# A change to a kernel

A Trainium2 kernel in Tile. Each change is traced through the code before it is run; then its result is given, and at the end why.

## The inputs

From the reference program:

~~~python
D_MODEL = 2048
BATCH = 1
SEQ = 512
DEPTH = 1
N_META = 16
EPS = 1e-6
D_MIX = D_MODEL
GLA_WIDTH = D_MIX // 4
GLA_HEADS = 4
GLA_DV = GLA_WIDTH // GLA_HEADS
GLA_DK = GLA_DV // 2
GLA_RANK = 16
GLA_TAU = 16.0
GLA_CHUNK = 64
DIFF_WIDTH = D_MIX // 4
DIFF_HEADS = 4
DIFF_DV = DIFF_WIDTH // DIFF_HEADS
DIFF_DQK = DIFF_DV // 2
Q_BLOCK = 128
N_BUCKETS = 32
MAX_DISTANCE = 128
SSD_WIDTH = D_MIX // 2
SSD_HEADDIM = 64
SSD_HEADS = SSD_WIDTH // SSD_HEADDIM
SSD_GROUPS = 2
SSD_STATE = 128
SSD_CONV = 5
SSD_CHUNK = 128
SSD_CONV_DIM = SSD_WIDTH + 2 * SSD_GROUPS * SSD_STATE
IN_SIZES = (
    GLA_HEADS * GLA_DK, GLA_HEADS * GLA_DK, GLA_WIDTH, GLA_WIDTH, 2 * GLA_RANK,
    2 * DIFF_HEADS * DIFF_DQK, 2 * DIFF_HEADS * DIFF_DQK, DIFF_WIDTH, DIFF_WIDTH,
    SSD_WIDTH, SSD_CONV_DIM, 2 * SSD_HEADS,
)
IN_TOTAL = sum(IN_SIZES)
kernel_name = 'hybrid_gla_diffattn_ssd_encoder'
_first_inputs = setup_inputs
_narrow_inputs = setup_inputs
~~~

The reference program's inputs, by name, type and shape:

~~~text
x: float32 [1, 512, 2048]
meta_tokens: float32 [16, 2048]
rel_bias: float32 [32, 4]
final_norm_w: float32 [2048]
norm_w: float32 [1, 2048]
w_in: float32 [1, 2048, 6208]
w_out: float32 [1, 2048, 2048]
gla_wa2: float32 [1, 2, 16, 256]
gla_ba: float32 [1, 2, 256]
gla_norm_w: float32 [1, 128]
diff_lambda: float32 [1, 4, 64]
diff_norm_w: float32 [1, 128]
conv_w: float32 [1, 5, 1536]
conv_b: float32 [1, 1536]
ssd_A_log: float32 [1, 2, 16]
ssd_dt_bias: float32 [1, 2, 16]
ssd_D: float32 [1, 16]
ssd_norm_w: float32 [1, 1024]
~~~

## The kernel

This version passes the check below.

~~~python
from contextlib import ExitStack
import math
import concourse.bass as bass
import concourse.tile as tile
from concourse import mybir
from concourse._compat import with_exitstack
F32 = mybir.dt.float32
F32R = mybir.dt.float32r
U32 = mybir.dt.uint32
AF = mybir.ActivationFunctionType
ALU = mybir.AluOpType
AX = mybir.AxisListType
PSUM = bass.MemoryType.PSUM
DRAM = bass.MemoryType.DRAM
P = 128
NM = 16
S = 512
L = NM + S
HA = NM + 2 * P
HB = L - HA
HL = L // 2
D = 2048
KT = D // P
EPS = 1e-6
NC = 4
C_GQ, C_GK, C_GV, C_GG, C_CODE = 0, 256, 512, 1024, 1536
C_DQ, C_DK, C_DV, C_DG = 1568, 2080, 2592, 3104
C_Z, C_X, C_B, C_C, C_DT = 3616, 4640, 5664, 5920, 6176
NTAB = 1040
LAMBDA_INIT = 0.8 - 0.6 * math.exp(-0.3 * 0)
M_ID, M_LE, M_GE, M_ONE, M_DU, M_GT, M_LT, M_LEC, M_GEC = range(9)
def mm(nc, out, lhsT, rhs, start=True, stop=True):
    nc.tensor.matmul(out, lhsT=lhsT, rhs=rhs, start=start, stop=stop)
@with_exitstack
def encoder_kernel(ctx, tc, x, meta, rel_bias, final_norm_w, norm_w, w_in, w_out, gla_wa2, gla_ba,
                   gla_norm_w, diff_lambda, diff_norm_w, conv_w, conv_b, A_log, dt_bias, ssd_D,
                   ssd_norm_w, masks, umask, onehot, pick, out):
    nc = tc.nc
    ctx.enter_context(nc.allow_low_precision(reason="operands split exactly into two float32r parts"))
    ctx.enter_context(nc.allow_non_contiguous_dma(reason="small parameter rows"))
    const = ctx.enter_context(tc.tile_pool(name="const", bufs=1))
    upool = ctx.enter_context(tc.tile_pool(name="upool", bufs=1))
    wpool = ctx.enter_context(tc.tile_pool(name="wpool", bufs=2))
    wk = ctx.enter_context(tc.tile_pool(name="wk", bufs=1))
    small = ctx.enter_context(tc.tile_pool(name="small", bufs=4))
    dram = ctx.enter_context(tc.tile_pool(name="dram", bufs=1, space=DRAM))
    ps_m = ctx.enter_context(tc.tile_pool(name="ps_m", bufs=4, space=PSUM))
    ps_b = ctx.enter_context(tc.tile_pool(name="ps_b", bufs=4, space=PSUM))
    def pm():
        return ps_m.tile([P, 512], F32, name="pm", tag="pm")
    def pb():
        return ps_b.tile([P, 512], F32, name="pb", tag="pb")
    BUFS = {"ya": 12, "o": 8, "st": 12, "ev": 4, "w": 8}
    def slot(tag, shape=None, dt=F32, name=None):
        return wk.tile(shape or [P, 532], dt, name=name or tag, tag=tag, bufs=BUFS[tag])
    def cpy(out, in_, **kw):
        nc.scalar.activation(out, in_, AF.Copy, **kw)
    tt = nc.vector.tensor_tensor
    ts_ = nc.vector.tensor_scalar
    stt = nc.vector.scalar_tensor_tensor
    gtt = nc.gpsimd.tensor_tensor
    xv = x.rearrange("b (t p) d -> (b t) p d", p=P)
    xt = {}
    def load_x(t):
        for j in range(4):
            xt[t, j] = slot("ya" if t < 2 else "o", [P, 512], name="xt")
            nc.sync.dma_start(xt[t, j], xv[t][:, j * 512:(j + 1) * 512])
    warm = const.tile([P, 1], F32, name="warm")
    nc.vector.memset(warm, 0.0)
    nc.scalar.activation(warm, warm, AF.Exp)
    for i in range(2):
        mt = wpool.tile([P, 1024], F32, name="mt", tag="whi" if i else "wlo")
        nc.sync.dma_start(mt[0:NM], meta[:, i * 1024:(i + 1) * 1024])
        for j in range(2):
            xt[4, 2 * i + j] = mt[:, j * 512:(j + 1) * 512]
    load_x(0)
    mtile = const.tile([P, 5, P], F32, name="masks")
    nc.sync.dma_start(mtile[:, M_ID], masks[M_ID])
    ident = mtile[:, M_ID, :]
    load_x(1)
    vecs = slot("st", [92, P], name="vecs")
    nc.sync.dma_start(vecs[0:16], norm_w.rearrange("o (k p) -> (o k) p", p=P))
    nc.sync.dma_start(vecs[16:76], conv_w.rearrange("o k (j p) -> (o k j) p", p=P))
    nc.sync.dma_start(vecs[76:88], conv_b.rearrange("o (j p) -> (o j) p", p=P))
    nc.sync.dma_start(vecs[88:92].rearrange("h (z k) -> h z k", z=2),
                        gla_ba.rearrange("o z (h k) -> (o h) z k", h=4))
    mhalf = const.tile([P, 8], F32, name="mhalf")
    nc.gpsimd.memset(mhalf, -0.5)
    def rstd(ss, n, cols, rows=P):
        v = small.tile([P, 8], F32, name="rs_v", tag="rs_v")
        r = small.tile([P, 8], F32, name="rs_r", tag="rs_r")
        ts_(v[0:rows, 0:cols], ss, 1.0 / n, EPS, ALU.mult, ALU.add)
        gtt(r[0:rows, 0:cols], v[0:rows, 0:cols], mhalf[0:rows, 0:cols], ALU.pow)
        return r
    def wtile(shape, dt, name, tag):
        if tag is None:
            return wpool.tile(shape, dt, name=name, tag=name)
        return slot(tag, shape, dt, name=name)
    def wsplit(parts, shape, raw_tag=None, tag=None):
        raw = wtile(shape, F32, "wraw", raw_tag)
        for dst, src in parts(raw):
            nc.sync.dma_start(dst, src)
        hi = wtile(shape, F32R, "whi", tag)
        lo = wtile(shape, F32R, "wlo", tag)
        with tc.high_priority():
            cpy(hi, raw)
            tt(lo, raw, hi.bitcast(F32), ALU.subtract)
        return hi, lo
    win = w_in.rearrange("o (k p) c -> p (o k) c", p=P)
    wout = w_out.rearrange("o (k p) c -> p (o k) c", p=P)
    def t1_weights(c0, nk, tag):
        out_ = []
        for k0 in range(0, KT, 8):
            raw = wpool.tile([P, 8, P], F32, name="wraw")
            nc.sync.dma_start(raw, win[:, k0:k0 + 8, c0:c0 + P])
            for i in range(0, 8, nk):
                hi = slot(tag, [P, nk, P], F32R, name="whi")
                lo = slot(tag, [P, nk, P], F32R, name="wlo")
                cpy(hi, raw[:, i:i + nk])
                tt(lo, raw[:, i:i + nk], hi.bitcast(F32), ALU.subtract)
                out_.append((hi, lo))
        return out_
    def t1_half(acc, ws, hf):
        nk = KT // len(ws)
        o, us = (acc[0][:, 0:HA], slice(0, HA)) if hf == 0 else (acc[1][:, 0:HB], slice(HA, L))
        for k in range(KT):
            hi, lo = ws[k // nk]
            for n, (wt, ur) in enumerate(((hi, uh[k]), (hi, ul[k]), (lo, uh[k]))):
                mm(nc, o, wt[:, k % nk, :], ur[:, us], k == 0 and n == 0, k == KT - 1 and n == 2)
    def t1(cols, tokens=True):
        acc = (pm(), pm()) if tokens else (pm(),)
        for kc in range(2):
            ks = slice(kc * 8, kc * 8 + 8)
            c0 = cols[0][0]
            hi, lo = wsplit(lambda raw: [(raw, win[:, ks, c0:c0 + P])], [P, 8, P])
            for kk in range(8):
                k = kc * 8 + kk
                for n, (wt, ur) in enumerate(((hi, uh[k]), (hi, ul[k]), (lo, uh[k]))):
                    first = k == 0 and n == 0
                    last = k == KT - 1 and n == 2
                    if tokens:
                        mm(nc, acc[0][:, 0:HA], wt[:, kk, :], ur[:, 0:HA], first, last)
                        mm(nc, acc[1][:, 0:HB], wt[:, kk, :], ur[:, HA:L], first, last)
                    else:
                        mm(nc, acc[0], wt[:, kk, :], ur[:, NM:L], first, last)
        return acc if tokens else acc[0]
    def take(dst, acc, rows=slice(0, P), **kw):
        cpy(dst[rows, 0:HA], acc[0][rows, 0:HA], **kw)
        cpy(dst[rows, HA:L], acc[1][rows, 0:HB], **kw)
    def t2(src, c0, ah, al, off, order=tuple(range(KT)), nk=2):
        acc = [pm() for _ in range(NC)]
        for n in range(0, KT, nk):
            k0 = order[n]
            hi, lo = wsplit(lambda raw: [(raw, src[:, k0:k0 + nk, c0:c0 + 512])], [P, nk, 512])
            for t in range(NC):
                ts = slice(off + t * P, off + (t + 1) * P)
                for kk in range(nk):
                    k = k0 + kk
                    first = n == 0 and kk == 0
                    last = n == KT - nk and kk == nk - 1
                    mm(nc, acc[t], ah[k][:, ts], hi[:, kk, :], first, False)
                    mm(nc, acc[t], ah[k][:, ts], lo[:, kk, :], False, False)
                    mm(nc, acc[t], al[k][:, ts], hi[:, kk, :], False, last)
        return acc
    def v4(ap):
        return ap.rearrange("p (a b) -> p a b", a=4)
    uh = [upool.tile([P, L], F32R, name=f"uh{k}", tag=f"uh{k}") for k in range(KT)]
    ul = [upool.tile([P, L], F32R, name=f"ul{k}", tag=f"ul{k}") for k in range(KT)]
    b_w = t1_weights(C_B, 4, "st")
    comb_w = []
    for k0 in (0, 8):
        raw = slot("ev", [P, 8, 64], name="wraw")
        for i, c0 in enumerate((C_CODE, C_DT)):
            nc.sync.dma_start(raw[:, :, 32 * i:32 * i + 32], win[:, k0:k0 + 8, c0:c0 + 32])
        w_ = wpool.tile([P, 8, P], F32R, name="whi")
        cpy(w_[:, :, 0:64], raw)
        tt(w_[:, :, 64:P], raw, w_[:, :, 0:64].bitcast(F32), ALU.subtract)
        comb_w.append(w_)
    load_x(2)
    load_x(3)
    def comb_half(acc, hf):
        o, us = (acc[0][:, 0:HA], slice(0, HA)) if hf == 0 else (acc[1][:, 0:HB], slice(HA, L))
        for k in range(KT):
            for n, ur in enumerate((uh[k], ul[k])):
                mm(nc, o, comb_w[k // 8][:, k % 8, :], ur[:, us], k == 0 and n == 0, k == KT - 1 and n == 1)
    vt = const.tile([P, 92], F32, name="vt")
    pv = pb()
    nc.tensor.transpose(pv[:, 0:92], vecs, ident[0:92, 0:92])
    nc.vector.tensor_copy(vt, pv[:, 0:92])
    nw = vt[:, 0:16]
    gba = vt[:, 88:92]
    def normalize(t):
        rows = NM if t == 4 else P
        ss = small.tile([P, 1], F32, name="ss")
        ssq = small.tile([P, 5], F32, name="ssq", bufs=5)
        nc.gpsimd.memset(ssq[:, 4:5], EPS)
        for j in range(4):
            scr = slot("w")
            if j < (2 if t < 2 else 3):
                nc.scalar.activation(scr[0:rows, 0:512], xt[t, j][0:rows], AF.Square, scale=D ** -0.5,
                                     accum_out=ssq[0:rows, j:j + 1])
            else:
                nc.vector.tensor_tensor_reduce(scr[0:rows, 0:512], xt[t, j][0:rows], xt[t, j][0:rows], 1.0 / D, 0.0,
                                               ALU.mult, ALU.add, ssq[0:rows, j:j + 1])
        nc.vector.tensor_reduce(ss[0:rows], ssq[0:rows], AX.X, ALU.add)
        r = small.tile([P, 1], F32, name="r")
        gtt(r[0:rows], ss[0:rows], mhalf[0:rows, 0:1], ALU.pow)
        for j in range(4):
            if j == 3:
                cpy(xt[t, j][0:rows], xt[t, j][0:rows], scale=r[0:rows, 0:1])
            else:
                ts_(xt[t, j][0:rows], xt[t, j][0:rows], r[0:rows, 0:1], None, ALU.mult)
    def features(parts, us):
        for k in range(KT):
            pt = pb()
            n = 0
            for t in parts:
                rows = NM if t == 4 else P
                nc.tensor.transpose(pt[:, n:n + rows], xt[t, k // 4][0:rows, (k % 4) * P:(k % 4 + 1) * P],
                                    ident[0:rows, 0:rows])
                n += rows
            cpy(uh[k][:, us], pt[:, 0:n], scale=nw[:, k:k + 1])
            stt(ul[k][:, us], pt[:, 0:n], nw[:, k:k + 1], uh[k][:, us].bitcast(F32), ALU.mult, ALU.subtract)
    for t in (4, 0, 1):
        normalize(t)
    features((4, 0, 1), slice(0, HA))
    comb_ps, b_ps = (pm(), pm()), (pm(), pm())
    t1_half(b_ps, b_w, 0)
    comb_half(comb_ps, 0)
    for t in (2, 3):
        normalize(t)
    features((2, 3), slice(HA, L))
    t1_half(b_ps, b_w, 1)
    comb_half(comb_ps, 1)
    ut = const.tile([P, P], U32, name="umask")
    nc.sync.dma_start(ut, umask)
    row32 = const.tile([P, 80], F32, name="row32")
    nc.sync.dma_start(row32[:, 0:32], dt_bias.rearrange("o z h -> o (z h)").broadcast_to([P, 32]))
    nc.sync.dma_start(row32[:, 32:64], A_log.rearrange("o z h -> o (z h)").broadcast_to([P, 32]))
    nc.sync.dma_start(row32[:, 64:80], ssd_D.broadcast_to([P, 16]))
    gn = const.tile([P, 2, P], F32, name="gn")
    nc.sync.dma_start(gn[:, 0], gla_norm_w.broadcast_to([P, P]))
    nc.sync.dma_start(gn[:, 1], diff_norm_w.broadcast_to([P, P]))
    ts_(gn[:, 0], gn[:, 0], 0.5, None, ALU.mult)
    ts_(gn[:, 1], gn[:, 1], 1.0 - LAMBDA_INIT, 0.5, ALU.mult, ALU.mult)
    nc.sync.dma_start(mtile[:, 1:5], masks[1:5].rearrange("m p q -> p m q"))
    mstr = slot("w", [P, 4, P], name="mstr")
    nc.sync.dma_start(mstr, masks[5:9].rearrange("m p q -> p m q"))
    pks = slot("w", [P, 32], name="pks")
    nc.sync.dma_start(pks, pick.rearrange("p z h -> p (z h)"))
    pkr = const.tile([P, 32], F32R, name="pkr")
    cpy(pkr, pks)
    cwx = const.tile([P, 5, 8], F32, name="cwx")
    cwb = const.tile([P, 5, 4], F32, name="cwb")
    cvv = vt[:, 16:76].rearrange("p (k j) -> p k j", j=12)
    cbb = const.tile([P, 12], F32, name="cbb")
    ts_(cwx, cvv[:, :, 0:8], 0.25, None, ALU.mult)
    ts_(cwb, cvv[:, :, 8:12], 0.5, None, ALU.mult)
    ts_(cbb[:, 0:8], vt[:, 76:84], 0.25, None, ALU.mult)
    ts_(cbb[:, 8:12], vt[:, 84:88], 0.5, None, ALU.mult)
    comb = const.tile([P, L], F32, name="comb")
    for acc, us, n in ((comb_ps[0], slice(0, HA), HA), (comb_ps[1], slice(HA, L), HB)):
        cpy(comb[0:64, us], acc[64:P, 0:n])
        tt(comb[0:64, us], acc[0:64, 0:n], comb[0:64, us], ALU.add)
    ptd = pb()
    for c in range(NC):
        nc.tensor.transpose(ptd[:, c * P:c * P + 64], comb[0:64, NM + c * P:NM + (c + 1) * P], ident[0:64, 0:64])
    ptm = pb()
    nc.tensor.transpose(ptm[0:NM, 0:64], comb[0:64, 0:NM], ident[0:64, 0:64])
    dts = slot("w", [P, 3, 5, 32], name="dts")
    dtx, sp_e, sp_u = dts[:, 0], dts[:, 1], dts[:, 2]
    nc.gpsimd.memset(dtx, 0.0)
    tt(dtx[:, 0:4], v4(ptd)[:, :, 32:64], row32[:, None, 0:32].broadcast_to([P, 4, 32]), ALU.add)
    tt(dtx[0:NM, 4], ptm[0:NM, 32:64], row32[0:NM, 0:32], ALU.add)
    sp_l = slot("w", [P, 5, 32], name="sp_l")
    dtt = const.tile([P, 5, 32], F32, name="dtt")
    nc.scalar.activation(sp_e, dtx, AF.Abs)
    nc.scalar.activation(sp_e, sp_e, AF.Exp, scale=-1.0)
    ts_(sp_u, sp_e, 1.0, None, ALU.add)
    nc.scalar.activation(sp_l, sp_u, AF.Ln)
    stt(sp_e, sp_u, -1.0, sp_e, ALU.add, ALU.subtract)
    nc.scalar.activation(sp_u, sp_l, AF.Exp, scale=-1.0)
    tt(sp_e, sp_e, sp_u, ALU.mult)
    tt(sp_l, sp_l, sp_e, ALU.subtract)
    stt(dtt, dtx, 0.0, sp_l, ALU.max, ALU.add)
    ea = const.tile([P, 32], F32, name="ea")
    nc.scalar.activation(ea, row32[:, 32:64], AF.Exp)
    at = const.tile([P, 5, 32], F32, name="at")
    stt(at, dtt, -1.0, ea[:, None, :].broadcast_to([P, 5, 32]), ALU.mult, ALU.mult)
    pd = pb()
    for j, (m, z) in enumerate(((M_GT, 0), (M_LE, 0), (M_LT, 1), (M_GE, 1), (M_ONE, 0), (M_ONE, 1))):
        mm(nc, pd[:, j * 64:(j + 1) * 64], mstr[:, m - M_GT] if m >= M_GT else mtile[:, m, :],
           at[:, 0:4, z * 16:z * 16 + 16])
    mm(nc, pd[0:NM, 384:400], mstr[0:NM, 0, 0:NM], at[0:NM, 4, 0:16])
    dec = const.tile([P, 6, 4, 16], F32, name="dec")
    nc.scalar.activation(dec.rearrange("p a b c -> p (a b c)"), pd[:, 0:384], AF.Exp)
    Xs = const.tile([P, 2, 4, 16], F32, name="Xs")
    px = pb()
    for z in range(2):
        mm(nc, px[:, z * 64:(z + 1) * 64], mstr[:, 2 + z], at[:, 0:4, z * 16:z * 16 + 16])
    ts_(Xs[:, 0].rearrange("p c h -> p (c h)"), px[:, 0:64], -1.0, None, ALU.mult)
    nc.vector.tensor_copy(Xs[:, 1].rearrange("p c h -> p (c h)"), px[:, 64:128])
    Xr = slot("w", [P, S], F32R, name="Xr")
    for z in range(2):
        px = pb()
        for c in range(NC):
            mm(nc, px[0:32, c * P:(c + 1) * P], at[:, c, :], mstr[:, 2 + z])
        zs = slice(32 * z, 32 * z + 32)
        cpy(Xr[zs], px[0:32])
        tt(Xr[64 + 32 * z:96 + 32 * z], px[0:32], Xr[zs].bitcast(F32), ALU.subtract)
    xem = const.tile([NM, 16], F32, name="xem")
    nc.scalar.activation(xem, pd[0:NM, 384:400], AF.Exp)
    tt(xem, xem, dtt[0:NM, 4, 0:16], ALU.mult)
    xef = const.tile([P, 2, 4, 16], F32, name="xef")
    tt(xef[:, 0], dtt[:, 0:4, 0:16], dec[:, 0], ALU.mult)
    tt(xef[:, 1], dtt[:, 0:4, 16:32], dec[:, 2], ALU.mult)
    dtd = const.tile([P, 4, 16], F32, name="dtd")
    tt(dtd, dtt[:, 0:4, 0:16], dtt[:, 0:4, 16:32], ALU.subtract)
    def conv_tile(j, tag, cps=None):
        if cps is None:
            cps = t1([(C_X + j * P, P, 0)])
        xp = slot("ev", name="xp")
        nc.gpsimd.memset(xp[:, 0:2], 0.0)
        nc.gpsimd.memset(xp[:, 530:532], 0.0)
        take(xp[:, 2:530], cps)
        cw = cwx[:, :, j] if j < 8 else cwb[:, :, j - 8]
        acc = slot(tag, [P, L], name="acc")
        ts_(acc, xp[:, 0:L], cw[:, 0:1], cbb[:, j:j + 1], ALU.mult, ALU.add)
        for k in range(1, 5):
            stt(acc, xp[:, k:k + L], cw[:, k:k + 1], acc, ALU.mult, ALU.add)
        th = slot("ev", [P, L], name="th")
        nc.scalar.activation(th, acc, AF.Tanh, scale=2.0 if j < 8 else 1.0)
        stt(acc, th, 1.0, acc, ALU.add, ALU.mult)
        return acc
    def hb(ap):
        return ap[:, :, None].broadcast_to([ap.shape[0], ap.shape[1], 64])
    def h3(ap):
        return ap.rearrange("p (h d) -> p h d", d=64)
    def bc(ap):
        return ap[:, :, None].broadcast_to([P, 4, P])
    scd = const.tile([P, 2, NC], F32, name="scd")
    dfac = const.tile([P, NC, 16], F32, name="dfac")
    yacc = {}
    def ssd_decay(g):
        em = []
        for h in range(g * 8, g * 8 + 8):
            dtm = slot("w", [P, 4, P], name="dtm")
            gtt(dtm, mtile[:, None, M_LE, :].broadcast_to([P, 4, P]), bc(dtd[:, :, h]), ALU.mult)
            gtt(dtm, dtm, bc(dtt[:, 0:4, 16 + h]), ALU.add)
            sg = slot("w", [P, 4, P], name="sg")
            for z in range(2):
                px = pb()
                mm(nc, px, pkr[:, z * 16 + h:z * 16 + h + 1].broadcast_to([P, P]), Xr)
                for c in range(NC):
                    if z == 0:
                        nc.scalar.activation(sg[:, c], px[:, c * P:(c + 1) * P], AF.Identity, bias=Xs[:, 0, c, h:h + 1])
                    else:
                        stt(sg[:, c], px[:, c * P:(c + 1) * P], Xs[:, 1, c, h:h + 1], sg[:, c], ALU.subtract, ALU.min)
            m = slot("ya", [P, 4, P], name="m")
            nc.scalar.activation(m, sg, AF.Exp)
            tt(m, m, dtm, ALU.mult)
            em.append(m)
        return em
    def halves(src, hi, lo):
        cpy(hi, src)
        tt(lo, src, hi.bitcast(F32), ALU.subtract)
    def mm3(out, a, b):
        mm(nc, out, a[0], b[0], True, False)
        mm(nc, out, a[0], b[1], False, False)
        mm(nc, out, a[1], b[0], False, True)
    def ssd_group(g, em):
        BT = conv_tile(8 + g, "st", b_ps if g == 0 else None)
        CT = conv_tile(10 + g, "st")
        xfs = [conv_tile(4 * g + j, "o") for j in range(4)]
        G8 = slice(g * 8, g * 8 + 8)
        G8b = slice(16 + g * 8, 24 + g * 8)
        def cs(c):
            return slice(0, NM) if c == 4 else slice(NM + c * P, NM + (c + 1) * P)
        Bt = [slot("st", [P, 4, P], F32R, name="Bt") for _ in range(2)]
        pt = pb()
        for c in range(NC):
            nc.tensor.transpose(pt[:, c * P:(c + 1) * P], BT[:, cs(c)], ident)
        halves(v4(pt), *Bt)
        CTs = [slot("st", [P, L], F32R, name="CTs") for _ in range(2)]
        halves(CT, *CTs)
        Btm = small.tile([NM, P], F32, name="Btm", bufs=2)
        pt = pb()
        nc.tensor.transpose(pt[0:NM, 0:P], BT[:, 0:NM], ident)
        nc.vector.tensor_copy(Btm, pt[0:NM, 0:P])
        sc = slot("st", [P, 4, P], name="sc")
        pt = pb()
        for c in range(NC):
            mm(nc, pt[:, c * P:(c + 1) * P], BT[:, cs(c)], CT[:, cs(c)])
        cpy(sc, v4(pt))
        for c in range(NC):
            junk = small.tile([P, P], F32, name="junk", bufs=2)
            nc.vector.tensor_tensor_reduce(junk, sc[:, c], ident, 1.0, 0.0, ALU.mult, ALU.add, scd[:, g, c:c + 1])
            stt(dfac[:, c, G8], dtt[:, c, G8b], scd[:, g, c:c + 1], row32[:, 64 + g * 8:72 + g * 8],
                ALU.mult, ALU.add)
        xk = {}
        for c in (4, 0, 1, 2, 3):
            rows = NM if c == 4 else P
            pt = pb()
            for j in range(4):
                nc.tensor.transpose(pt[0:rows, j * P:(j + 1) * P], xfs[j][:, cs(c)], ident)
            xk[c] = slot("st", [P, 512], name="xk")
            cpy(xk[c][0:rows], pt[0:rows])
        for c in range(NC):
            py = pb()
            for i, m in enumerate(em):
                if c == 0:
                    tt(m, m, sc, ALU.mult)
                for hh in (slice(0, 64), slice(64, P)):
                    mm(nc, py[hh, i * 64:(i + 1) * 64], m[:, c, hh], xk[c][:, i * 64:(i + 1) * 64])
            ys = slot("o" if g else "ya", [P, 512], name="ya")
            yacc[g, c] = ys
            gtt(h3(ys), h3(xk[c]), hb(dfac[:, c, G8]), ALU.mult)
            tt(ys, py, ys, ALU.add)
        def state(z, c, S0):
            rows = NM if c == 4 else P
            xe = slot("w", [P, 512], name="xe")
            fac = xem[:, G8] if c == 4 else xef[:, z, c, G8]
            gtt(h3(xe[0:rows]), h3(xk[c][0:rows]), hb(fac), ALU.mult)
            p_ = pb()
            if c == 4:
                mm(nc, p_, Btm, xe[0:rows])
            else:
                xs = [slot("w", [P, 512], F32R, name="xs") for _ in range(2)]
                halves(xe, *xs)
                mm3(p_, [b_[:, c] for b_ in Bt], xs)
            Sn = slot("w", [P, 512], name="Sn")
            if S0 is None:
                cpy(Sn, p_)
            else:
                gtt(h3(Sn), h3(S0), hb(dec[:, 4 + z, c, G8]), ALU.mult)
                tt(Sn, p_, Sn, ALU.add)
            return Sn
        def yoff(z, c, S0):
            p_ = pb()
            Ss = [slot("w", [P, 512], F32R, name="Ss") for _ in range(2)]
            halves(S0, *Ss)
            mm3(p_, [c_[:, cs(c)] for c_ in CTs], Ss)
            t_ = slot("w", [P, 512], name="yo")
            tt(h3(t_), h3(p_), hb(dec[:, 1 + 2 * z, c, G8]), ALU.mult)
            gtt(yacc[g, c], yacc[g, c], t_, ALU.add)
        Sf = state(0, 4, None)
        Sb = state(1, 3, None)
        for i in range(4):
            yoff(0, i, Sf)
            if i < 3:
                Sf = state(0, i, Sf)
                yoff(1, 2 - i, Sb)
            if i < 2:
                Sb = state(1, 2 - i, Sb)
    for g in range(2):
        ssd_group(g, ssd_decay(g))
    def tok(acc, tag, cuts, name):
        vf = slot("ev", [P, L], name="vf")
        take(vf, acc)
        main, rest = cuts
        pt = pb()
        for c in range(4):
            nc.tensor.transpose(pt[:, c * P:(c + 1) * P], vf[:, main + c * P:main + (c + 1) * P], ident)
        v = slot(tag, [P, 4, P], name=name)
        nc.vector.tensor_copy(v, v4(pt))
        pt = pb()
        nc.tensor.transpose(pt[0:NM, 0:P], vf[:, rest:rest + NM], ident)
        vm = small.tile([NM, P], F32, name=name + "m", bufs=4 if name == "vd" else 2)
        nc.vector.tensor_copy(vm, pt[0:NM, 0:P])
        return v, vm
    wa = const.tile([32, 4, P], F32, name="wa")
    nc.gpsimd.memset(wa, 0.0)
    for z in range(2):
        nc.gpsimd.dma_start(wa[16 * z:16 * z + 16, :, 64 * z:64 * z + 64],
                            gla_wa2[:, z].rearrange("o r (h k) -> (o r) h k", h=4))
    F, B = slice(0, 64), slice(64, 128)
    og = [slot("o", [P, 512], name="og") for _ in range(NC)]
    def flat(tl):
        return tl.rearrange("p c t -> p (c t)")
    def decays(h, reset):
        t_ = slot("w", [P, L], name="gt")
        G = slot("w", [P, L], name="G")
        for hf in range(2):
            hs = slice(hf * HL, (hf + 1) * HL)
            pg = pb()
            mm(nc, pg[:, 0:HL], wa[:, h, :], comb[0:32, hs])
            nc.scalar.activation(t_[:, hs], pg[:, 0:HL], AF.Abs, bias=gba[:, h:h + 1])
            ts_(G[:, hs], pg[:, 0:HL], gba[:, h:h + 1], 0.0, ALU.add, ALU.min)
        nc.scalar.activation(t_, t_, AF.Exp, scale=-1.0)
        nc.scalar.activation(t_, t_, AF.Ln, bias=1.0)
        X = slot("w", [P, L], name="X")
        tt(G, G, t_, ALU.subtract)
        nc.vector.tensor_tensor_scan(X, reset, G, 0.0, ALU.mult, ALU.add)
        Xx = v4(X[:, NM:L])
        tot = small.tile([P, 4], F32, name="tot", tag="tot")
        mid = small.tile([P, 4], F32, name="mid", tag="mid")
        sin = small.tile([P, 4], F32, name="sin", tag="sin")
        gdec = small.tile([P, 4], F32, name="gdec", tag="gdec")
        zr = small.tile([P, 4], F32, name="zr", tag="zr")
        nc.vector.tensor_copy(tot, Xx[:, :, 127])
        nc.vector.tensor_copy(mid[F], Xx[F, :, 63])
        ts_(mid[B], Xx[B, :, 63], -1.0, None, ALU.mult)
        tt(X[B], G[B], X[B], ALU.subtract)
        nc.vector.tensor_copy(sin[F], mid[F])
        tt(sin[B], mid[B], tot[B], ALU.add)
        nc.scalar.activation(sin, sin, AF.Exp, scale=1.0 / 16)
        nc.scalar.activation(gdec, tot, AF.Exp, scale=1.0 / 16)
        nc.vector.tensor_copy(zr[F], tot[F])
        nc.gpsimd.memset(zr[B], 0.0)
        E = [slot("st", [P, 4, P], name=f"E{i}") for i in range(3)]
        tt(E[0], Xx, bc(mid), ALU.subtract)
        tt(E[2], bc(zr), Xx, ALU.subtract)
        nc.scalar.activation(E[1], E[0], AF.Exp, scale=-1.0 / 16)
        nc.scalar.activation(E[0], E[0], AF.Exp, scale=1.0 / 16)
        nc.scalar.activation(E[2], E[2], AF.Exp, scale=1.0 / 16)
        Em = small.tile([64, NM], F32, name="Em", tag="Em")
        tt(Em, X[F, NM - 1:NM].broadcast_to([64, NM]), X[F, 0:NM], ALU.subtract)
        nc.scalar.activation(Em, Em, AF.Exp, scale=1.0 / 16)
        return E, Em, sin, gdec
    def gla_decays(p):
        reset = slot("w", [P, L], name="reset")
        nc.gpsimd.memset(reset, 1.0)
        nc.gpsimd.memset(reset[:, 0:1], 0.0)
        for c in range(NC):
            nc.gpsimd.memset(reset[:, NM + c * P:NM + c * P + 1], 0.0)
        return [decays(2 * p + i, reset) for i in range(2)]
    def gla_pair(p, dd):
        kps = t1([(C_GK + p * P, P, 0)])
        kf = slot("ev", [P, L], name="kf")
        take(kf, kps)
        qps = t1([(C_GQ + p * P, P, 0)], tokens=False)
        qf = slot("ev", [P, S], name="qf")
        cpy(qf, qps, scale=0.125)
        kout = []
        for i in range(2):
            E, Em, sin, gdec = dd[i]
            hr = slice(64 * i, 64 * i + 64)
            kd = slot("w", [P, L], name="kd")
            for z in (F, B):
                cpy(kd[z], kf[hr])
            tt(flat(E[1]), flat(E[1]), kd[:, NM:L], ALU.mult)
            tt(flat(E[2]), flat(E[2]), kd[:, NM:L], ALU.mult)
            tt(Em, Em, kd[F, 0:NM], ALU.mult)
            pt = pb()
            for c in range(4):
                nc.tensor.transpose(pt[:, c * P:(c + 1) * P], E[2][:, c], ident)
            ko = slot("w", [P, 4, P], name="ko")
            cpy(ko, v4(pt))
            pt = pb()
            nc.tensor.transpose(pt[0:NM, 0:64], Em, ident[0:64, 0:64])
            km = small.tile([NM, 64], F32, name="km", bufs=2)
            nc.vector.tensor_copy(km, pt[0:NM, 0:64])
            kout.append((ko, km))
        for i in range(2):
            E = dd[i][0]
            qd = slot("w", [P, S], name="qd")
            for z in (F, B):
                cpy(qd[z], qf[64 * i:64 * i + 64])
            tt(flat(E[0]), flat(E[0]), qd, ALU.mult)
        after = gla_decays(1) if p == 0 else None
        for i in range(2):
            h = 2 * p + i
            E, Em, sin, gdec = dd[i]
            ko, km = kout[i]
            v, vm = tok(t1([(C_GV + h * P, P, 0)]), "ya", (NM, 0), "gv")
            Sp = slot("w", [P, 4, P], name="Sp")
            nc.gpsimd.memset(Sp[B, 3], 0.0)
            pt = pb()
            mm(nc, pt[0:64, 0:P], km, vm)
            nc.vector.tensor_copy(Sp[F, 0], pt[0:64, 0:P])
            pc = pb()
            for c in range(4):
                mm(nc, pc[:, c * P:(c + 1) * P], ko[:, c], v[:, c])
            for c in range(3):
                stt(Sp[F, c + 1], Sp[F, c], gdec[F, c:c + 1], pc[F, c * P:(c + 1) * P], ALU.mult, ALU.add)
            for c in (3, 2, 1):
                stt(Sp[B, c - 1], Sp[B, c], gdec[B, c:c + 1], pc[B, c * P:(c + 1) * P], ALU.mult, ALU.add)
            tt(Sp, Sp, bc(sin), ALU.mult)
            pf_, pk_ = pb(), pb()
            H0, H1 = slice(0, 64), slice(64, 128)
            for c in range(4):
                pf, pk = pf_[:, c * P:(c + 1) * P], pk_[:, c * P:(c + 1) * P]
                mm(nc, pf[:, H1], E[1][F, c], E[0][F, c, H1])
                mm(nc, pf[H0, H0], E[1][F, c, H0], E[0][F, c, H0])
                mm(nc, pf[H1, H0], E[1][B, c, H1], E[0][B, c, H0])
                mm(nc, pk[H0, H0], E[1][B, c, H0], E[0][B, c, H0])
                mm(nc, pk[H1, H1], E[1][B, c, H1], E[0][B, c, H1])
            A = slot("w", [P, 4, P], name="A")
            tt(A, v4(pf_), mtile[:, None, M_DU, :].broadcast_to([P, 4, P]), ALU.mult)
            for hh in (H0, H1):
                nc.vector.copy_predicated(A[hh, :, hh], ut[hh, None, hh].broadcast_to([64, 4, 64]),
                                          v4(pk_[hh])[:, :, hh])
            po = pb()
            for c in range(4):
                mm(nc, po[:, c * P:(c + 1) * P], A[:, c], v[:, c], True, False)
                mm(nc, po[:, c * P:(c + 1) * P], E[0][:, c], Sp[:, c], False, True)
            ss = small.tile([P, 4], F32, name="ssd4")
            for c in range(4):
                junk = small.tile([P, P], F32, name="junk", bufs=2)
                nc.scalar.activation(junk, po[:, c * P:(c + 1) * P], AF.Square, accum_out=ss[:, c:c + 1])
            r = rstd(ss, P, 4)
            for c in range(4):
                ts_(og[c][:, h * P:(h + 1) * P], po[:, c * P:(c + 1) * P], r[:, c:c + 1], None, ALU.mult)
        return after
    dd = gla_decays(0)
    def silu2(g):
        th = slot("ev", [P, 512], name="th")
        nc.scalar.activation(th, g, AF.Tanh, scale=0.5)
        stt(th, th, 1.0, g, ALU.add, ALU.mult)
        return th
    for g in range(2):
        snw = slot("st", [P, 512], name="snw")
        nc.gpsimd.dma_start(snw, ssd_norm_w[:, g * 512:(g + 1) * 512].broadcast_to([P, 512]))
        acc = t2(win, C_Z + g * 512, uh, ul, NM)
        for c in range(NC):
            s_ = silu2(acc[c])
            y = yacc[g, c]
            tt(y, y, s_, ALU.mult)
            ss = small.tile([P, 1], F32, name="ss")
            nc.scalar.activation(s_, y, AF.Square, accum_out=ss)
            r = rstd(ss, 512, 1)
            stt(y, y, r[:, 0:1], snw, ALU.mult, ALU.mult)
    gla_pair(1, gla_pair(0, dd))
    rb = const.tile([32, 4], F32, name="rb")
    nc.gpsimd.dma_start(rb, rel_bias)
    tabd = dram.tile([4, NTAB], F32, name="tabd")
    for i in range(0, NTAB, 512):
        n = min(512, NTAB - i)
        oh = slot("w", [32, 512], name="oh")
        nc.gpsimd.dma_start(oh[:, 0:n], onehot[:, i:i + n])
        p_ = pb()
        mm(nc, p_[0:4, 0:n], rb, oh[:, 0:n])
        tb = slot("w", [4, 512], name="tb")
        nc.vector.tensor_copy(tb[:, 0:n], p_[0:4, 0:n])
        nc.gpsimd.dma_start(tabd[:, i:i + n], tb[:, 0:n])
    tabr = dram.tile([4, P, NTAB], F32, name="tabr")
    for h in range(4):
        nc.gpsimd.dma_start(tabr[h], tabd[h:h + 1, :].broadcast_to([P, NTAB]))
    lp = slot("w", [P, 4, 64], name="lp")
    nc.gpsimd.dma_start(lp.rearrange("p a b -> p (a b)"),
                        diff_lambda.rearrange("o a b -> o (a b)").broadcast_to([P, 256]))
    ls = const.tile([P, 4], F32, name="ls")
    for i in range(2):
        tt(lp[:, 2 * i], lp[:, 2 * i], lp[:, 2 * i + 1], ALU.mult)
        nc.vector.tensor_reduce(ls[:, i:i + 1], lp[:, 2 * i], AX.X, ALU.add)
    nc.scalar.activation(ls[:, 0:2], ls[:, 0:2], AF.Exp)
    stt(ls[:, 2:3], ls[:, 1:2], -LAMBDA_INIT, ls[:, 0:1], ALU.add, ALU.subtract)
    nlam = ls[:, 2:3]
    vd = [tok(t1([(C_DV + h * P, P, 0)]), "ya", (0, 512), "vd") for h in range(4)]
    od = [slot("ya", [P, 512], name="od") for _ in range(NC)]
    def attention(h):
        bt = wk.tile([P, 912], F32, name="bt", tag="bt", bufs=1)
        r0 = tabr[h, 0:1, 0:1]
        nc.gpsimd.dma_start(bt, bass.AP(tensor=r0.tensor, offset=r0.offset + 127, ap=[[NTAB - 1, P], [1, 912]]))
        kps = t1([(C_DK + h * P, P, 0)])
        kh = [slot("st", [P, L], F32R, name="kh") for _ in range(2)]
        kl = [slot("st", [P, L], F32R, name="kl") for _ in range(2)]
        AB = [(slice(64 * i, 64 * i + 64), slice(64 - 64 * i, 128 - 64 * i)) for i in range(2)]
        for i, (a, b) in enumerate(AB):
            for ps, us, n in ((kps[0], slice(0, HA), HA), (kps[1], slice(HA, L), HB)):
                for r_ in (a, b):
                    cpy(kh[i][r_, us], ps[a, 0:n])
                    tt(kl[i][r_, us], ps[a, 0:n], kh[i][a, us].bitcast(F32), ALU.subtract)
        qps = t1([(C_DQ + h * P, P, 0)], tokens=False)
        qs = [slot("st", [P, S], F32R, name="qs") for _ in range(2)]
        for i, (a, b) in enumerate(AB):
            cpy(qs[i][a], qps[a], scale=0.125)
            stt(qs[i][b], qps[a], 0.125, qs[i][a].bitcast(F32), ALU.mult, ALU.subtract)
        return bt, kh, kl, qs
    def softmax(h, b, src):
        bt, kh, kl, qs = src
        bs = slice(b * P, (b + 1) * P)
        sm = small.tile([P, 8], F32, name="sm")
        pr = []
        for i in range(2):
            p = slot("w", [P, L], name="p")
            for hf in range(2):
                hs = slice(hf * HL, (hf + 1) * HL)
                ps = pb()
                mm(nc, ps[:, 0:HL], qs[i][:, bs], kh[i][:, hs], True, False)
                mm(nc, ps[:, 0:HL], qs[i][:, bs], kl[i][:, hs], False, True)
                nc.vector.tensor_tensor_reduce(p[:, hs], ps[:, 0:HL], bt[:, 128 * (3 - b) + hf * HL:128 * (3 - b) + (hf + 1) * HL],
                                               1.0, -3.0e38, ALU.add, ALU.max, sm[:, 2 * hf + i:2 * hf + i + 1])
            pr.append(p)
        tt(sm[:, 4:6], sm[:, 0:2], sm[:, 2:4], ALU.max)
        ts_(sm[:, 4:6], sm[:, 4:6], -1.0, None, ALU.mult)
        for i in range(2):
            nc.scalar.activation(pr[i], pr[i], AF.Exp, bias=sm[:, 4 + i:5 + i], accum_out=sm[:, 6 + i:7 + i])
        rr = small.tile([P, 4], F32, name="rr")
        nc.vector.reciprocal(rr[:, 0:2], sm[:, 6:8])
        stt(rr[:, 2:3], rr[:, 1:2], nlam, sm[:, 6:7], ALU.mult, ALU.mult)
        stt(pr[0], pr[1], rr[:, 2:3], pr[0], ALU.mult, ALU.add)
        return pr[0], rr
    def values(h, b, w_, rr):
        v, vm = vd[h]
        pt = pb()
        for c in range(4):
            nc.tensor.transpose(pt[:, c * P:(c + 1) * P], w_[:, c * P:(c + 1) * P], ident)
        wT = slot("w", [P, 512], name="wT")
        cpy(wT, pt)
        po = pb()
        nc.tensor.transpose(po[0:NM, 128:256], w_[:, 512:528], ident)
        wT2 = small.tile([NM, P], F32, name="wT2", bufs=2)
        nc.vector.tensor_copy(wT2, po[0:NM, 128:256])
        for c in range(4):
            mm(nc, po[:, 0:P], wT[:, c * P:(c + 1) * P], v[:, c], c == 0, False)
        mm(nc, po[:, 0:P], wT2, vm, False, True)
        junk = small.tile([P, P], F32, name="junk", bufs=2)
        ss = small.tile([P, 1], F32, name="ss")
        nc.scalar.activation(junk, po[:, 0:P], AF.Square, scale=rr[:, 0:1], accum_out=ss)
        r = rstd(ss, P, 1)
        ts_(od[b][:, h * P:(h + 1) * P], po[:, 0:P], r[:, 0:1], rr[:, 0:1], ALU.mult, ALU.mult)
    pend = None
    for h in range(4):
        src = attention(h)
        for b in range(NC):
            w_, rr = softmax(h, b, src)
            if pend:
                values(*pend)
            pend = (h, b, w_, rr)
    values(*pend)
    for o_, i, col in ((og, 0, C_GG), (od, 1, C_DG)):
        for c in range(NC):
            gtt(v4(o_[c]), v4(o_[c]), gn[:, i][:, None, :].broadcast_to([P, 4, P]), ALU.mult)
        acc = t2(win, col, uh, ul, NM)
        for c in range(NC):
            s_ = silu2(acc[c])
            tt(o_[c], o_[c], s_, ALU.mult)
    korder = tuple(range(8, 16)) + tuple(range(0, 4)) + tuple(range(4, 8))
    mh, ml = [None] * KT, [None] * KT
    for k in korder:
        pt = pb()
        for c in range(NC):
            src, j = (og[c], k) if k < 4 else ((od[c], k - 4) if k < 8 else (yacc[(k - 8) // 4, c], k % 4))
            nc.tensor.transpose(pt[:, c * P:(c + 1) * P], src[:, j * P:(j + 1) * P], ident)
        mh[k] = upool.tile([P, S], F32R, name=f"mh{k}", tag=f"uh{k}")
        ml[k] = upool.tile([P, S], F32R, name=f"ml{k}", tag=f"ul{k}")
        cpy(mh[k], pt)
        tt(ml[k], pt, mh[k].bitcast(F32), ALU.subtract)
    hx, fw = {}, []
    for b in range(4):
        f = slot("st", [P, 512], name="fw")
        nc.scalar.dma_start(f, final_norm_w.rearrange("(o d) -> o d", o=1)[:, b * 512:(b + 1) * 512].broadcast_to([P, 512]))
        fw.append(f)
        for t in range(NC):
            hx[t, b] = slot("ya" if b < 2 else "o", [P, 512], name="hx")
            nc.scalar.dma_start(hx[t, b], xv[t][:, b * 512:(b + 1) * 512])
    hss = const.tile([P, 4, 5], F32, name="hss")
    nc.gpsimd.memset(hss[:, :, 3], EPS)
    ov = out.rearrange("(t p) d -> t p d", p=P)
    def residual(t, b, acc):
        tt(hx[t, b], acc, hx[t, b], ALU.add)
        junk = slot("ev", [P, 512], name="junk")
        nc.scalar.activation(junk, hx[t, b], AF.Square, scale=D ** -0.5, accum_out=hss[:, t, b:b + 1])
    def out_products(o, t, k, hi, lo, first, last):
        ts = slice(t * P, (t + 1) * P)
        mm(nc, o, mh[k][:, ts], hi, first, False)
        mm(nc, o, mh[k][:, ts], lo, False, False)
        mm(nc, o, ml[k][:, ts], hi, False, last)
    for b in range(3):
        acc = t2(wout, b * 512, mh, ml, 0, korder)
        for t in range(NC):
            residual(t, b, acc[t])
        for t in range(NC):
            gtt(hx[t, b], hx[t, b], fw[b], ALU.mult)
    acc = [pm() for _ in range(NC)]
    kept = []
    nc.vector.tensor_reduce(hss[:, :, 4], hss[:, :, 0:4], AX.X, ALU.add)
    for n in range(0, KT, 2):
        k0 = korder[n]
        if n in (8, 10):
            ws = [(k, *wsplit(lambda raw: [(raw, wout[:, k:k + 1, 1536:2048])], [P, 1, 512], None, "w"))
                  for k in (k0, k0 + 1)]
            ws = [(k, hi[:, 0, :], lo[:, 0, :]) for k, hi, lo in ws]
        else:
            hi, lo = wsplit(lambda raw: [(raw, wout[:, k0:k0 + 2, 1536:2048])], [P, 2, 512])
            ws = [(k0 + i, hi[:, i, :], lo[:, i, :]) for i in range(2)]
        if n >= 8:
            kept += ws
            continue
        for t in range(NC):
            for k, hi, lo in ws:
                out_products(acc[t], t, k, hi, lo, k == korder[0], False)
    for t in range(NC):
        for k, hi, lo in kept:
            out_products(acc[t], t, k, hi, lo, False, k == korder[-1])
        with tc.high_priority():
            tt(hx[t, 3], acc[t], hx[t, 3], ALU.add)
            junk = slot("ev", [P, 512], name="junk")
            ss = small.tile([P, 1], F32, name="ss")
            nc.vector.tensor_tensor_reduce(junk, hx[t, 3], hx[t, 3], 1.0 / D, hss[:, t, 4:5], ALU.mult, ALU.add, ss)
            r = small.tile([P, 1], F32, name="r")
            gtt(r, ss, mhalf[:, 0:1], ALU.pow)
            cpy(hx[t, 0], hx[t, 0], scale=r[:, 0:1])
            cpy(hx[t, 1], hx[t, 1], scale=r[:, 0:1])
            ts_(hx[t, 2], hx[t, 2], r[:, 0:1], None, ALU.mult)
            stt(hx[t, 3], hx[t, 3], r[:, 0:1], fw[3], ALU.mult, ALU.mult)
            for b in (2, 0, 3, 1):
                nc.sync.dma_start(ov[t][:, b * 512:(b + 1) * 512], hx[t, b])
_INS = ['x', 'meta_tokens', 'rel_bias', 'final_norm_w', 'norm_w', 'w_in', 'w_out', 'gla_wa2', 'gla_ba',
        'gla_norm_w', 'diff_lambda', 'diff_norm_w', 'conv_w', 'conv_b', 'ssd_A_log', 'ssd_dt_bias',
        'ssd_D', 'ssd_norm_w']
def _consts():
    import numpy as np
    i = np.arange(P)
    r, c = i[:, None], i[None, :]
    masks = np.stack([r == c, r <= c, r >= c, r + c >= 0, r + c >= 0, r > c, r < c,
                      (r <= c) * 1.0 - (r < 64), (r >= c) * 1.0 - (r >= 64)]).astype(np.float32)
    masks[M_DU] = 1.0 + np.eye(P, dtype=np.float32)
    umask = (r > c).astype(np.uint32)
    rel = np.arange(NTAB) - (S + NM - 1)
    n = np.abs(rel)
    nf = np.maximum(n, 1).astype(np.float32)
    large = 8 + (np.log(nf / np.float32(8)) / np.float32(math.log(16.0)) * np.float32(8)).astype(np.int32)
    large = np.minimum(large, 15)
    bucket = np.where(rel > 0, 16, 0) + np.where(n < 8, n, large)
    onehot = (np.arange(32)[:, None] == bucket[None, :]).astype(np.float32)
    pick = np.zeros((P, 2, 16), np.float32)
    for z in range(2):
        for h in range(16):
            pick[48 * z + h, z, h] = pick[64 + 48 * z + h, z, h] = 1.0
    return {'masks': masks, 'umask': umask, 'onehot': onehot, 'pick': pick}
def build(arrays):
    import concourse.bacc as bacc
    nc = bacc.Bacc("TRN2", target_bir_lowering=False, num_devices=1)
    args = [nc.dram_tensor(k, v.shape, mybir.dt.from_np(v.dtype), kind="ExternalInput").ap()
            for k, v in arrays.items()]
    args.append(nc.dram_tensor("out_0_dram", (S, D), F32, kind="ExternalOutput").ap())
    with tile.TileContext(nc, schedule_with_timeline_sim=True) as tc:
        encoder_kernel(tc, *args)
    return nc
def kernel(**inputs):
    import numpy as np
    from concourse.bass_utils import run_bass_kernel_spmd
    arrays = {f"in_{k}_dram": np.ascontiguousarray(inputs[k]) for k in _INS}
    arrays.update({f"in_{k}_dram": v for k, v in _consts().items()})
    nc = build(arrays)
    r = run_bass_kernel_spmd(nc, [arrays], core_ids=[0])
    return r.results[0]["out_0_dram"].reshape(1, S, D)
~~~

## The check

Each version is built for the chip and then run in the instruction-level simulator with its race detector on. The run must end, and the outputs must be finite and agree with the reference within bounds. A version can fail by a data race, a semaphore race, a deadlock, NaN or inf, wrong values, a read of memory that it has not written, or a refusal by the build. The simulator fills memory that was never written with NaN and refuses most reads of bytes that still belong to an earlier tile. Tile gives a tile its slot at its first write; tiles of one tag take their slots in the order in which the code first writes them, while other ready work may be reordered; a deadlock over slots is found when the kernel is built.

## Change 1, to the kernel above

~~~diff
--- before.py
+++ after.py
@@ -580,7 +580,8 @@
             H0, H1 = slice(0, 64), slice(64, 128)
             for c in range(4):
                 pf, pk = pf_[:, c * P:(c + 1) * P], pk_[:, c * P:(c + 1) * P]
-                mm(nc, pf[:, H1], E[1][F, c], E[0][F, c, H1])
+                mm(nc, pf[H0, H1], E[1][F, c, H0], E[0][F, c, H1])
+                mm(nc, pf[H1, H1], E[1][F, c, H1], E[0][F, c, H1])
                 mm(nc, pf[H0, H0], E[1][F, c, H0], E[0][F, c, H0])
                 mm(nc, pf[H1, H0], E[1][B, c, H1], E[0][B, c, H0])
                 mm(nc, pk[H0, H0], E[1][B, c, H0], E[0][B, c, H0])
~~~

### Trace

1. The diff has one hunk, in `gla_pair`, inside `for c in range(4)`.
 - Removed: `mm(nc, pf[:, H1], E[1][F, c], E[0][F, c, H1])`, with K=64, M=128, N=64.
 - Added: `mm(nc, pf[H0, H1], E[1][F, c, H0], E[0][F, c, H1])` and the same line with H1 as output partitions and weight columns. Each has K=64, M=64, N=64.
 - The bank is that of `pf_`, tag `pb`. No tag, shape of a tile, DMA or pool changes.

2. Are the values the same? The output partition index is the weight column index. Weight columns 0-63 go to partitions 0-63 and columns 64-127 to partitions 64-127. The moving operand is identical. For c=0 the outputs are `pf_` columns 64-127, for c=2 columns 320-383, and for c=3 columns 448-511. The two blocks together cover the removed block exactly, so the arithmetic is unchanged.

3. Are the operands legal? Both lie in SBUF, float32, starting at partition 0 with 64 rows. Outputs start at partition 0 or 64 in PSUM, and each stays within one 2 KiB bank. Row position follows the operands' start partition, and column position follows the output's. The new positions are (0,0) and (0,64), both allowed.

4. Do the default `start=True` flags clear something that is still needed? The first new matmul clears bits in quadrants 0-1 of the bank and the second in quadrants 2-3. Every product here is a single matmul with start and stop, so no partial sum is open. Only bits are cleared, never data. This suspicion closes on `start=True, stop=True` in `mm`.

5. Is all that is read written? `tt(A, v4(pf_), ...)` reads the full bank. Per c, the four blocks (H0,H1), (H1,H1), (H0,H0), (H1,H0) fill it. `pk_` is read only on `[:, :, hh]` for partitions hh, the two diagonal blocks, both still written. E[0] and E[1] come from `decays` and are multiplied by `qd` and `kd` before this point. The reads are a subset of the old ones.

6. Which array tiles now write the `pf_` bank? For c=0, in issue order:
 - a: `pf[H0, H1]`, operands F, position (0,0), quadrants 0-1.
 - b: `pf[H1, H1]`, operands F, position (0,64), quadrants 2-3.
 - d: `pf[H0, H0]`, operands F, position (0,0), quadrants 0-1.
 - e: `pf[H1, H0]`, operands B, position (64,64), quadrants 2-3.
 Then come the two `pk` products, at (64,0) and (64,64).

7. Can b and e be in flight together? Both are 64-row by 64-column tiles, with rows 0-63 for b and rows 64-127 for e, so they share no cells. Their outputs share the bank and quadrants 2-3, though the columns differ (64-127 against 0-63). The Trainium skill's PSUM page states that two TensorE writes from different row tiles of one tiling mode into one bank and quadrant raise a collision, with an error at four or more fp32 columns. Here N is 64. Disjoint columns do not help, because the whole bank in a quadrant is one resource.

8. Does something order them? Only d stands between, and it uses rows 0-63 and columns 0-63, sharing no cell with e. All four are on the TensorE queue, so Tile adds no semaphore: two TensorE instructions in one tile get queue order only, which is not enough across row tiles. In-order start and completion (TensorE page) still allows matmuls on distinct row groups to overlap by nearly their whole length, with starts about 4 ns apart. No line waits between b and e.

9. Was the same pair present before? The removed matmul was 64 rows by 128 columns, a different tiling shape from e. The measured collision is for tiles of one mode. Within the 64x64 shape, the old `pf_` writers were d at (0,0) and e at (64,64), in different quadrants and hence harmless. The split creates the first same-shape pair on quadrants 2-3. How the mixed shapes are kept apart, the Trainium skill does not say.

10. Later trips: e of c=0 and b of c=1 are again the same pair in reverse, with the two `pk` products and a between them. Trips c=1, 2, 3 repeat b against e. The `pk_` bank receives only B-row products, so it has no such pair. `A` and `copy_predicated` wait for the matmuls through Tile's tracking.

11. Weighing: values, coverage, legality and flags close. The open fault is b against e in the `pf_` bank, met at c=0 of the first head. The forecast is a PSUM bank conflict. The remaining doubt is whether the simulator's detector models row tiles of one mode; if it does not, the version would pass with correct values.

Verdict before the run: it fails with a data race (chance of passing: 35 in 100).

### Result

The version failed with a data race.

~~~text
PsumBankConflict: PSUM bank conflict (core 0): PE WRITE(pb_4166) and the earlier PE WRITE(pb_4166) both use PSUM bank 6, partitions 64-95, and nothing orders them: the earlier instruction is PE instruction #2319 and engine PE is only synchronized with PE instructions through #2278. PSUM collision: two Tensor Engine matmuls from different row tiles (stationary operands at SBUF partitions 0 and 64, tiling mode 64x64) write the same PSUM bank quadrant (partitions 64-127 and 64-127) without ordering. The PE array runs different row tiles of one tiling mode concurrently; on trn2 this is NRT error 1004 (PSUM_COLLISION) at 4 or more fp32 columns per matmul and silently wrong sums at 1-2 columns.
Prior Instruction I-4169 :  PE Matmult out=[dt.float32@pb_4166_set+32832:[[512, 64], [1, 64]]] in=[dt.float32@E0_3086_set+64:[[512, 64], [1, 64]], dt.float32@E1_3087_set+64:[[512, 64], [1, 64]]] start_tensor_calc=True stop_tensor_calc=True tile_size=(64, 64) tile_position=(0, 64) 
Current Instruction I-4171 :  PE Matmult out=[dt.float32@pb_4166_set+32768:[[512, 64], [1, 64]]] in=[dt.float32@E0_3086_set+32768:[[512, 64], [1, 64]], dt.float32@E1_3087_set+32832:[[512, 64], [1, 64]]] start_tensor_calc=True stop_tensor_calc=True tile_size=(64, 64) tile_position=(64, 64) 
~~~

## Trying a fix

Step 7 found it: I-4169 is b at (0, 64), I-4171 is e at (64, 64), both in `pb_4166`, bank 6. A repair must separate row tiles by bank; `pk_` already takes only B-row products, so e belongs there, with its readers adjusted.

~~~diff
--- before.py
+++ after.py
@@ -584,9 +584,11 @@
                 mm(nc, pf[H1, H1], E[1][F, c, H1], E[0][F, c, H1])
                 mm(nc, pf[H0, H0], E[1][F, c, H0], E[0][F, c, H0])
-                mm(nc, pf[H1, H0], E[1][B, c, H1], E[0][B, c, H0])
+                mm(nc, pk[H1, H0], E[1][B, c, H1], E[0][B, c, H0])
                 mm(nc, pk[H0, H0], E[1][B, c, H0], E[0][B, c, H0])
                 mm(nc, pk[H1, H1], E[1][B, c, H1], E[0][B, c, H1])
             A = slot("w", [P, 4, P], name="A")
-            tt(A, v4(pf_), mtile[:, None, M_DU, :].broadcast_to([P, 4, P]), ALU.mult)
+            tt(A[H0], v4(pf_[H0]), mtile[H0, None, M_DU, :].broadcast_to([64, 4, P]), ALU.mult)
+            tt(A[H1, :, H1], v4(pf_[H1])[:, :, H1], mtile[H1, None, M_DU, H1].broadcast_to([64, 4, 64]), ALU.mult)
+            nc.vector.tensor_copy(A[H1, :, H0], v4(pk_[H1])[:, :, H0])
             for hh in (H0, H1):
                 nc.vector.copy_predicated(A[hh, :, hh], ut[hh, None, hh].broadcast_to([64, 4, 64]),
~~~

All `pf_` writers now use rows 0-63 and all `pk_` writers rows 64-127, so no bank holds two row tiles. `A` is still filled completely: `M_DU` is one in the moved off-diagonal block, so a plain copy gives the same values. The unwritten blocks of both banks are never read. No tile is added. The remaining risk is a refused slice or a conflict hidden behind the first. Chance of passing: 90 in 100.

The patched version passed the check.

The run confirms the cure: the patched version passed, though it was not run on a chip. Both split products stay. `pf_` keeps the F-row products and `pk_` takes the B-row ones, so no order between them is needed. The price is on the vector side, where the single `tt` that filled `A` becomes two `tt` and a `tensor_copy`. The changed lines were tested together, and the new read of `pk_` depends on the moved product. Separate banks are not the only repair, as the try says they must be: an order between b and e would also meet the rule.

## Why change 1 failed

The deciding rule is on the Trainium skill's PSUM page, and the message repeats it: TensorE writes from different row tiles of one tiling mode must not meet unordered in one bank and quadrant, and disjoint columns give no protection. Before the change, the block in question belonged to a 64x128 product, which is not of the mode of the `pf[H1, H0]` product.

A chip would be harmed too: at 64 columns both sources give error 1004. Not run on a chip.

The trace in hindsight. The forecast was right. Steps 6 to 8 decided it, and they hold. The printed output offsets agree with the pair at c=0: 32768 is 64 rows of 512, and 32832 adds column 64. The result settles step 11's doubt, since the detector does model row tiles of one mode. Step 9 left open how mixed shapes are kept apart. The simulator accepted that mix in the kernel before the change, which settles nothing about a chip. The patched version no longer has the mix in `pf_`, where each product is now 64x64.

To carry over. When a TensorE product is split into smaller tiles, list each product's row position, tiling mode, and output bank and quadrants, and look for two different row tiles of one mode that write the same bank and quadrant with nothing ordering them, even at disjoint columns.
